# A change to a kernel

A Trainium2 kernel in Tile. Each change is traced through the code before it is run; then its result is given, and at the end why.

## The inputs

From the reference program:

~~~python
D_MODEL = 1024
BATCH = 1
SEQ = 2048
DEPTH = 1
HEAD_DIM = 64
MIX_WIDTH = D_MODEL
FOX_HEADS = (MIX_WIDTH // 2) // HEAD_DIM
SWA_Q_HEADS = (MIX_WIDTH // 2) // HEAD_DIM
SWA_KV_HEADS = 2
SWA_GROUP = SWA_Q_HEADS // SWA_KV_HEADS
WINDOW = 128
Q_BLOCK = 128
ROPE_THETA = 10000.0
RMS_EPS = 1e-6
FOX_W = FOX_HEADS * HEAD_DIM
SWA_W = SWA_Q_HEADS * HEAD_DIM
SWA_KV_W = SWA_KV_HEADS * HEAD_DIM
IN_SIZES = (FOX_W, FOX_W, FOX_W, FOX_HEADS, FOX_W, SWA_W, SWA_KV_W, SWA_KV_W, SWA_W)
IN_WIDTH = FOX_W * 4 + FOX_HEADS + SWA_W * 2 + SWA_KV_W * 2
N_META = 16
MIX_WIDTH_2 = D_MODEL
ATTN_WIDTH = MIX_WIDTH_2 // 2
HGRN_WIDTH = MIX_WIDTH_2 - ATTN_WIDTH
ATTN_HEADS = 8
ATTN_HEAD_DIM = ATTN_WIDTH // ATTN_HEADS
KV_RANK = 128
IDX_HEADS = 4
IDX_DIM = 64
TOPK_MAX = 256
HGRN_EXPAND = 128
HGRN_HEADS = HGRN_WIDTH // HGRN_EXPAND
HGRN_CHUNK = 64
REL_BUCKETS = 32
REL_MAX_DIST = 128
DN_ALPHA = (2 * DEPTH) ** 0.25
DN_BETA = (8 * DEPTH) ** -0.25
EPS = 1e-6
def setup_inputs(seed=0):
    out = dict(first_inputs(seed))
    for name, value in second_inputs(seed + 1).items():
        if name != "x":
            out[name + "_2"] = value
    return out
def setup_inputs(seed=0):
    import zlib
    import numpy as np
    out = dict(_drawn_inputs(seed))
    spreads = {}
    factors = {'sinks': 8.0,
     'meta_tokens_2': 6.66,
     'rel_bias_2': 8.0,
     'kv_norm_g_2': 8.0,
     'hgrn_norm_g_2': 2.851,
     'ln_b_2': 2.676}
    for name, (base, spread) in spreads.items():
        noise = np.random.default_rng([zlib.crc32(name.encode()), seed]).standard_normal(out[name].shape)
        drawn = base * np.exp(spread * noise) if base else spread * noise
        out[name] = __import__('jax').numpy.asarray(drawn.astype(out[name].dtype))
    for name, factor in factors.items():
        out[name] = (out[name] * factor).astype(out[name].dtype)
    return out
~~~

## The kernel

This version passes the check below. Parts that the changes do not touch are left out, as marked.

~~~python
import math
from contextlib import ExitStack
import numpy as np
import concourse.bass as bass
import concourse.tile as tile
from concourse import mybir
from concourse._compat import with_exitstack
F32 = mybir.dt.float32
F32R = mybir.dt.float32r
BF = mybir.dt.bfloat16
F16 = mybir.dt.float16
I32 = mybir.dt.int32
# ... lines 13 to 15 left out
AX = mybir.AxisListType
PSUM = bass.MemoryType.PSUM
DRAM = bass.MemoryType.DRAM
S = 2048
D = 1024
KK = D // 128
NT = S // 128
NG = S // 512
# ... lines 24 to 26 left out
NK = S + 16
TOPK = 256
LATE = -800
VA, ZA, QB, KB_, VB, ZB = 1024, 1544, 2056, 2568, 2696, 2824
def halves(c, heads):
    return [(c + 64 * h + 32 * a, 32) for a in range(2) for h in heads]
BLK1 = [("v", 0, [(VA, 256), (VB, 64), (1536, 8)]), ("v", 1, [(VA + 256, 256), (VB + 64, 64)]),
        ("ka", 0, [(512, 256)]), ("qa", 0, [(0, 256)]), ("ka", 1, [(768, 256)]), ("qa", 1, [(256, 256)]),
        ("kb", 0, halves(KB_, range(2))), ("qb", 0, halves(QB, range(4))), ("qb", 1, halves(QB, range(4, 8))),
        ("z", 0, [(ZA, 256)]), ("z", 1, [(ZA + 256, 256)]), ("z", 2, [(ZB, 256)]), ("z", 3, [(ZB + 256, 256)])]
SEL2 = [("kc", [(896, 68), (512, 128)]), ("qi", [(640, 256)])]
BLK2 = [("fh", [(1988, 256)]), ("fh", [(2244, 256)]), ("gh", [(3012, 256)]), ("gh", [(3268, 256)]),
        ("ga", [(964, 256)]), ("ga", [(1220, 256)]), ("qh", [(1476, 256)]), ("qh", [(1732, 256)]),
        ("qa", [(0, 256)]), ("qa", [(256, 256)]), ("ih", [(2500, 256)]), ("ih", [(2756, 256)])]
PST = 2
# ... lines 42 to 47 stand in the diff
ACAP, DCAP = 9, 12
LEVELS = (64, 32, 16, 8, 4, 2, 1)
BATCHES = [((2, 3, 4, 5, 6, 7), (8, 9, 10)), ((11, 12, 13), (14, 15))]
# ... lines 51 to 56 left out
def mix(a, b):
    x = [((k + 0.5) / len(l), f) for l in (a, b) for k, f in enumerate(l)]
    return [f for _, f in sorted(x, key=lambda t: t[0])]
def weave(main, side, lo=0.0, hi=1.0):
    n, m, done = len(main), len(side), 0
    for i, f in enumerate(main):
        f()
        x = ((i + 1) / n - lo) / (hi - lo)
        while done < m and done < x * m:
            side[done]()
            done += 1
    for f in side[done:]:
        f()
def consts(K):
# ... lines 71 to 74 left out
    K.idf = p.tile([128, 128], F32, name="idf")
    nc.vector.tensor_scalar(K.idf, jp, 0.0, None, op0=ALU.is_equal)
    K.idb = p.tile([128, 128], BF, name="idb")
    nc.vector.tensor_scalar(K.idb, jp, 0.0, None, op0=ALU.is_equal)
    K.idh = p.tile([128, 128], F16, name="idh")
    nc.vector.tensor_scalar(K.idh, jp, 0.0, None, op0=ALU.is_equal)
    js = p.tile([128, 128], I32, name="js")
    nc.gpsimd.iota(js, pattern=[[1, 128]], base=-127, channel_multiplier=1)
    K.jr = p.tile([128, 128], F32R, name="jr")
    nc.vector.tensor_scalar(K.jr, js, 0.0, None, op0=ALU.is_equal)
    K.jb = p.tile([128, 128], BF, name="jb")
    nc.vector.tensor_scalar(K.jb, js, 0.0, None, op0=ALU.is_equal)
    K.mR2 = p.tile([128, 256], BF, name="mR2")
    nc.vector.tensor_scalar(K.mR2[:, :128], jp, 0.0, NEG, op0=ALU.is_le, op1=ALU.mult)
    nc.vector.tensor_scalar(K.mR2[:, 128:], jp, 0.0, NEG, op0=ALU.is_gt, op1=ALU.mult)
    K.mT2 = p.tile([128, 256], BF, name="mT2")
    nc.vector.tensor_scalar(K.mT2[:, :128], jp, 0.0, NEG, op0=ALU.is_lt, op1=ALU.mult)
    nc.vector.tensor_scalar(K.mT2[:, 128:], jp, 0.0, NEG, op0=ALU.is_ge, op1=ALU.mult)
    K.mR = K.mR2[:, 128:]
    K.mT = K.mT2[:, :128]
    K.ones = p.tile([128, 128], F32, name="ones")
    nc.vector.memset(K.ones, 1.0)
    K.mhalf = p.tile([128, 16], F32, name="mhalf")
    nc.vector.memset(K.mhalf, -0.5)
    K.sc = p.tile([128, KK], F32, name="sc")
    for n in ("hs", "hinv", "xs", "xinv", "os", "oinv", "as_", "ainv", "ows", "owinv", "cs", "cinv", "gs", "ginv"):
        setattr(K, n, p.tile([128, 1], F32, name=n))
    for n in ("fq", "fk", "fc", "fci", "sq", "sk", "sc_", "sci", "dq", "dk", "dc", "dci"):
        setattr(K, n, p.tile([128, 2], F32, name=n))
    K.hn, K.xn, K.clim = (p.tile([128, 1], F32, name=n) for n in ("hn", "xn", "clim"))
    K.shift = p.tile([128, 1], F32, name="shift")
    nc.vector.memset(K.shift, SHIFT)
# ... lines 107 to 113 stand in the diff
    K.zrow = [p.tile([128, 4, 66], F16, name=f"zrow{i}") for i in range(2)]
    for z in K.zrow:
        nc.vector.memset(z, 0.0)
def rsqrt(K, out, ssq, n, eps, pool):
# ... lines 118 to 120 left out
    nc.gpsimd.tensor_tensor(out, t, K.mhalf[:ssq.shape[0], :ssq.shape[1]], op=ALU.pow)
def pow2(K, pool, pp, am, s, inv, tag="y"):
    nc = K.nc
    a = pool.tile([128, 1], F32, name="p2a", tag="p2a")
    nc.vector.tensor_reduce(a, am, axis=AX.X, op=ALU.max)
# ... lines 126 to 131 left out
    nc.vector.tensor_scalar(c.bitcast(I32), b.bitcast(I32), 0x7F800000, None, op0=ALU.bitwise_and)
# ... lines 133 to 135 left out
def absmax(K, out, x):
    K.nc.vector.tensor_reduce(out, x, axis=AX.X if len(x.shape) == 2 else AX.XY, op=ALU.max, apply_absolute_value=True)
def times(K, pool, name, *xs):
    nc = K.nc
    t = pool.tile([128, 1], F32, name=name, tag=name)
    a = xs[0]
    for b in xs[1:]:
# ... lines 143 to 154 stand in the diff
def score_scale(K, q, k, c, ci):
    nc = K.nc
    nc.vector.tensor_tensor(c, q, k, op=ALU.mult)
    nc.vector.reciprocal(ci, c)
def load_w(K, pool, pp, src, off, n, hinv, tag="pp", dst=None, names="", raws=None):
    nc = K.nc
    raws = [None] * 4 if raws is None else [raws[:, b, :, :n] for b in range(4)]
    am = pool.tile([128, 4], F32, name="wam", tag="wam" + names)
    for b in range(4):
        if raws[b] is None:
# ... lines 165 to 195 stand in the diff
        return load_w(K, pool, pp, *todo.pop(0)[:4], tag=tag) if todo else None
    if nxt:
        todo.pop(0)
    nxt = nxt or load()
    for b in blocks:
        if callable(b):
            b()
        else:
            cur, nxt = nxt, load()
            b[4](*cur)
# ... lines 206 to 211 left out
        nc.tensor.matmul(ps, lhsT=whi, rhs=hhi[:, kk, :], start=kk == 0, stop=False)
        nc.tensor.matmul(ps, lhsT=whi, rhs=hlo[:, kk, :], start=False, stop=False)
        nc.tensor.matmul(ps, lhsT=wlo, rhs=hhi[:, kk, :], start=False, stop=kk == KK - 1)
# ... lines 215 to 219 left out
        nc.tensor.matmul(ps, lhsT=hhi[:, kk, s], rhs=whi, start=kk == 0, stop=False)
        nc.tensor.matmul(ps, lhsT=hhi[:, kk, s], rhs=wlo, start=False, stop=False)
        nc.tensor.matmul(ps, lhsT=hlo[:, kk, s], rhs=whi, start=False, stop=kk == KK - 1)
def split2(K, hi, lo, src, scale=1.0):
    nc = K.nc
    nc.scalar.activation(hi, src, AF.Copy, scale=scale)
    nc.vector.scalar_tensor_tensor(lo, src, scale, f32(hi) if hi.dtype == F32R else hi, op0=ALU.mult, op1=ALU.subtract)
def rows64(d, h, r0, nh, c0, n, m=64):
# ... lines 228 to 232 left out
    hi = sp.tile([128, 512], F16, name="ehi")[:rows, :m]
    lo = sp.tile([128, 512], F16, name="elo")[:rows, :m]
# ... lines 235 to 238 left out
def heads_k(dA, dB, h, nh, c0, n, r0=0, m=64):
    return [rows64(d, h, r0, nh, c0, n, m) for d in (dA, dB)], [rows64(dB, h, 64 + r0, nh, c0, n, m)]
def heads_q(dA, dB, h, nh, c0, n, r0=0, m=64):
    return [rows64(dA, h, r0, nh, c0, n, m), rows64(dB, h, 64 + r0, nh, c0, n, m)], [rows64(dB, h, r0, nh, c0, n, m)]
def prologue(K, A, h):
    nc, tc = K.nc, K.tc
    with ExitStack() as s2:
        prw = s2.enter_context(tc.tile_pool(name="prw", bufs=1, reuse_waits="tile"))
        pre = s2.enter_context(tc.tile_pool(name="pre", bufs=2, reuse_waits="tile"))
# ... lines 248 to 255 left out
        def normal(g):
            xt = []
            for t in range(4):
# ... lines 259 to 261 left out
                jk = pre.tile([128, D], BF, name="jk", bufs=1)
# ... lines 263 to 300 left out
        nc.vector.tensor_scalar(G, G, K.hs, None, op0=ALU.mult)
# ... lines 302 to 315 left out
def blocks1(K, A, h, sp, wp, er, ps, pso, fa, am, amb, cum):
# ... lines 317 to 321 left out
    def store_rot(o, his, los):
        rows = o.shape[0]
        hi = sp.tile([128, 512], F16, name="ehi")[:rows]
        lo = sp.tile([128, 512], F16, name="elo")[:rows]
        nc.scalar.copy(hi, o)
        nc.gpsimd.tensor_tensor(lo, o, hi, op=ALU.subtract)
        for t, ds in ((hi, his), (lo, los)):
# ... lines 329 to 345 stand in the diff
                    p = ps.tile([128, 512], F32, name="pp")
                    mm3_T(K, p, w, c * 128, h[g])
                    to = heads_q(K.d_qA, K.d_qB, c0 * 4 + c * 2, 2, g * 512, 512) if kind == "qa" else \
                        heads_k(K.d_kA, K.d_kB, c0 * 4 + c * 2, 2, g * 512, 512)
# ... lines 350 to 364 stand in the diff
                p = [ps.tile([128, 512], F32, name="pp")[:m] for _ in range(2)]
                for a in range(2):
                    mm3_T(K, p[a], w, a * m, h[g])
                tb = [table(g, a)[:m] for a in range(2)]
                for a in range(2):
                    x, y = (sp.tile([128, 512], F32, name="ra", tag="ra", bufs=4)[:m] for _ in range(2))
                    nc.vector.scalar_tensor_tensor(x, p[a], inv[:m], tb[0], op0=ALU.mult, op1=ALU.mult)
                    nc.vector.scalar_tensor_tensor(y, p[1 - a], inv[:m], tb[1], op0=ALU.mult, op1=ALU.mult)
                    nc.gpsimd.tensor_tensor(x, x, y, op=ALU.add if a else ALU.subtract)
                    store_rot(x, *(heads_q(K.d_qbA, K.d_qbB, c0 * 4, 4, g * 512, 512, 32 * a, 32) if kind == "qb" else
# ... lines 375 to 383 stand in the diff
                rows = slice(t * 128, (t + 1) * 128)
                v = er.tile([128, 320], F32, name="er", tag="er")
                if kind == "z":
                    e = er.tile([128, 256], F32, name="th", tag="th")
# ... lines 388 to 394 stand in the diff
                nc.vector.tensor_reduce(am[:, 4 * c0:4 * c0 + 4, t], v[:, :256].rearrange("p (h d) -> p h d", h=4),
                                        axis=AX.X, op=ALU.max, apply_absolute_value=True)
                absmax(K, amb[:, c0, t:t + 1], v[:, 256:])
                nc.sync.dma_start(K.d_v[rows, c0 * 256:c0 * 256 + 256], v[:, :256])
                nc.sync.dma_start(K.d_vb[rows, c0 * 64:c0 * 64 + 64], v[:, 256:])
                if c0 == 0:
                    nc.vector.tensor_scalar(fa[:, t, :], p[:, 320:328], inv, None, op0=ALU.mult)
            if kind == "v" and c0 == 1:
                fox_gates(K, A, sp, pso, fa, am, cum, "spo")
                v_prep(K, sp, K.d_v, 512, 8, NT, K.d_vf, K.vscl)
                vs = sp.tile([128, 2], F32, name="vsclb", bufs=1)
                scale_of(K, sp, pso, amb, 2, K.vinvb, vs, "spo")
                v_prep(K, sp, K.d_vb, 128, 2, NT, K.d_vbf, vs)
                absmax(K, K.bnd[:, 0:1], am.rearrange("p a b -> p (a b)"))
                absmax(K, K.bnd[:, 1:2], amb.rearrange("p a b -> p (a b)"))
        return f
    out, off = [], 0
    for kind, c0, cols in BLK1:
# ... lines 413 to 430 left out
def prod_scale(K, pool, pp, a, b, s, inv, tag):
# ... lines 432 to 436 left out
    nc.vector.scalar_tensor_tensor(inv, t[:, 1:2], 2.0 ** 15, t[:, 3:4], op0=ALU.mult, op1=ALU.mult)
def gate_blocks(K, A, sp, er, ps, pso):
    nc = K.nc
    am = sp.tile([128, 1], F32, name="cam", bufs=1)
    absmax(K, am, K.sc)
    pow2(K, sp, pso, am, K.gs, K.ginv, "spo")
    chi, clo = (er.tile([128, KK], F16, name=f"c{n}", bufs=1) for n in ("hi", "lo"))
# ... lines 444 to 450 stand in the diff
                nc.tensor.matmul(p, lhsT=hi, rhs=whi, start=kk == 0, stop=False)
                nc.tensor.matmul(p, lhsT=hi, rhs=wlo, start=False, stop=False)
                nc.tensor.matmul(p, lhsT=lo, rhs=whi, start=False, stop=kk == KK - 1)
            g, r = (er.tile([128, 320], F32, name="er", tag="er")[:1, :256] for _ in range(2))
            nc.sync.dma_start(r, ap(A["b_ada_g"], b * 256, [[256, 1], [1, 256]]))
            nc.vector.scalar_tensor_tensor(g, p, inv[:1], r, op0=ALU.mult, op1=ALU.add)
            nc.sync.dma_start(r, ap(A["g_post"], b * 256, [[256, 1], [1, 256]]))
            nc.vector.tensor_tensor(g, g, r, op=ALU.mult)
            absmax(K, K.bnd[:1, 2 + b:3 + b], g)
            nc.sync.dma_start(ap(K.d_gg, b * 256, [[256, 1], [1, 256]]), g)
# ... lines 461 to 491 left out
def scale_of(K, pool, pp, am, nh, inv, s, tag="pp"):
    nc = K.nc
    a1 = pool.tile([128, nh], F32, name="a1", tag="a1")
    nc.vector.tensor_reduce(a1, am, axis=AX.X, op=ALU.max)
# ... lines 496 to 501 left out
    nc.vector.tensor_scalar(a3.bitcast(I32), a2.bitcast(I32), 0x7F800000, None, op0=ALU.bitwise_and)
# ... lines 503 to 509 left out
def v_prep(K, pool, src, ld, nh, nt, dst, scl, tail=0, tags=("vraw", "vv")):
    nc = K.nc
    for h in range(nh):
        s = scl[:, h:h + 1]
        hc = slice(h * 64, h * 64 + 64)
        for t0 in range(0, nt, 8):
            o = tail > 0 and t0 == 0
            n = 8 + o
            raw = pool.tile([128, 9, 64], F32, name="vraw", tag=tags[0], bufs=1)
# ... lines 519 to 549 left out
    nc.scalar.activation(e, e, AF.Exp, scale=-1.0)
# ... lines 551 to 559 left out
    nc.vector.tensor_tensor_scan(c, K.ones, row, 0.0, op0=ALU.mult, op1=ALU.add)
# ... lines 561 to 563 left out
    am = sp.tile([128, 2], F32, name="cma", tag="a1")
# ... lines 565 to 569 left out
        self.K, self.pp, self.sm, self.pm = K, pp, sm, pm
# ... lines 571 to 573 left out
        self.on = {}
# ... lines 575 to 580 left out
        K = self.K
# ... lines 582 to 584 left out
        hi = self.pp.tile([128, 512], F16, name="phi")[:m, :n]
        lo = self.pp.tile([128, 512], F16, name="plo")[:m, :n]
        nc.scalar.activation(p, s, AF.Exp, scale=ci[:m], bias=K.shift[:m])
# ... lines 588 to 592 left out
        e.tensor_tensor(lo, p, hi, op=ALU.subtract)
        return hi, lo
    def max_rows(self, mx, qa):
        K = self.K
# ... lines 597 to 609 left out
    def pv(self, o, hi, lo, v, first=False, last=False):
# ... lines 611 to 615 left out
    def norm(self, po, inv, h, dst, add=None, key="on"):
        nc = self.K.nc
        r = self.sm.tile([128, 4, 1], F32, name="r")
        if add is None:
            nc.vector.reciprocal(r, po[:, :, 0:1])
        else:
            nc.vector.tensor_tensor(r, po[:, :, 0:1], add, op=ALU.add)
            nc.vector.reciprocal(r, r)
        nc.vector.tensor_scalar(r, r, inv, None, op0=ALU.mult)
        if h % 2 == 0:
            self.on[key] = self.sm.tile([128, 4, 128], F32, name=key, tag=key)
        on = self.on[key]
        c = (h % 2) * 64
        nc.vector.tensor_tensor(on[:, :, c:c + 64], po[:, :, 1:65], r.to_broadcast([128, 4, 64]), op=ALU.mult)
        if h % 2:
            nc.sync.dma_start(dst, on)
def o_rows(d, ld, g, c):
    return ap(d, g * 512 * ld + c, [[ld, 128], [128 * ld, 4], [1, 128]])
class Swa:
    def __init__(self, K, A, op, sm, ps1, pst, pso, at):
        self.K, self.op, self.sm, self.ps1, self.pst, self.pso, self.at = K, op, sm, ps1, pst, pso, at
# ... lines 637 to 645 left out
        nc.vector.tensor_scalar(self.ci, K.sci, STEPS[1], None, op0=ALU.mult)
        self.keys = {}
    def load(self, g, kv):
        K, op = self.K, self.op
        nc = K.nc
        c0 = 128 if g == 0 else 0
        kc = slice(g * 512 - 128 + c0, g * 512 + 512)
        KA = op.tile([128, 640], F16, name="sKA")
        KB = op.tile([128, 640], F16, name="sKB")
# ... lines 655 to 658 left out
        self.keys[g, kv] = KA, KB, v
    def prepare(self, g, h):
        K, op, sm = self.K, self.op, self.sm
        nc = K.nc
        if h % 4 == 0:
            self.load(g, h // 4)
        KA = self.keys[g, h // 4][0]
        QA = op.tile([128, 512], F16, name="sQA")
        QB = op.tile([128, 512], F16, name="sQB")
        qc = slice(g * 512, g * 512 + 512)
        nc.sync.dma_start(QA[:64], K.d_qbA[h, :, qc])
        nc.sync.dma_start(QB, K.d_qbB[h, :, qc])
        mx = sm.tile([128, 4], F32, name="smx")
        es = sm.tile([128, 4, 1], F32, name="es")
        def score(s):
            k0 = 128 if g == 0 and s == 0 else s * 128
            w = 128 if g == 0 and s == 0 else 256
            p = self.ps1.tile([128, 512], F32, name="p1")
            nc.tensor.matmul(p[:, :w], lhsT=QA[:64, s * 128:s * 128 + 128], rhs=KA[:64, k0:k0 + w],
                             start=True, stop=True)
            jk = sm.tile([128, 256], BF, name="jk", bufs=1)
            nc.vector.tensor_tensor_reduce(jk[:, :w], p[:, :w], K.mR2[:, 256 - w:], 1.0, self.sks[:, h:h + 1],
                                           op0=ALU.add, op1=ALU.max, accum_out=mx[:, s:s + 1])
        def rows():
            z = self.at.max_rows(mx, QA)
            nc.vector.scalar_tensor_tensor(es[:, :, 0], z[:, :, 64], STEPS[0] / STEPS[1], z[:, :, 65], op0=ALU.mult,
                                           op1=ALU.add)
            nc.scalar.activation(es, es, AF.Exp, scale=self.ci[:, h // 4:h // 4 + 1], bias=self.sk[:, h:h + 1])
        return (QA, QB, es), [lambda s=s: score(s) for s in range(4)] + [rows]
    def main(self, g, h, ops):
        K, at = self.K, self.at
        nc = K.nc
        QA, QB, es = ops
        KA, KB, v = self.keys[g, h // 4]
# ... lines 693 to 698 left out
        po = []
        def block(b):
            if b == 0:
                po.append(self.pso.tile([128, 4, 65], F32, name="spo"))
# ... lines 703 to 718 left out
        def norm():
            at.norm(po[0], K.vinvb[:, h // 4:h // 4 + 1], h, o_rows(K.d_o, D, g, 512 + h // 2 * 128), add=es, key="son")
        return [lambda: block(0), lambda: block(1), norm]
def phase_first(K, A, sk):
    nc, tc = K.nc, K.tc
    K.wbufs, K.rbufs, K.wpool = 8, 4, WPOOL[0]
    with ExitStack() as st, ExitStack() as sr:
        left = lambda s_, n: s_.enter_context(tc.tile_pool(name=n, bufs=2, reuse_waits="tile"))
        right = lambda n, b=2: sr.enter_context(tc.tile_pool(name=n, bufs=b, side="right", reuse_waits="tile"))
        hp = st.enter_context(tc.tile_pool(name="h", bufs=1, reuse_waits="tile"))
        h = [tuple(hp.tile([128, KK, 512], F16, name=f"h{n}{g}") for n in ("hi", "lo")) for g in range(NG)]
        wp, er = left(st, "w"), left(st, "er")
        psp = lambda n, b: sr.enter_context(tc.tile_pool(name=n, bufs=b, space=PSUM, reuse_waits="tile"))
        ps = psp("pp", 2)
        pro = prologue(K, A, h)
        next(pro)
        nxt = load_w(K, wp, ps, A["w_in"], 0, sum(n for _, n in BLK1[0][2]), K.hinv)
# ... lines 736 to 738 left out
        op, pp, sm = right("fxo"), right("fxp", 3), right("fxs")
        ps1, pst, pso = psp("fxp1", 2), psp("fxpt", PST), psp("fxpo", 1)
        fa = er.tile([128, NT, 8], F32, name="fa", bufs=1)
        am = er.tile([128, 8, NT], F32, name="am", bufs=1)
        amb = er.tile([128, 2, NT], F32, name="amb", bufs=1)
        ones_rows(K, er)
# ... lines 745 to 764 stand in the diff
                p = ps1.tile([128, 512], F32, name="p1")
                nc.tensor.matmul(p[:, :w], lhsT=QA[:69, s * 128:s * 128 + 128], rhs=KA[:69, u * 512:u * 512 + w],
                                 start=True, stop=not last)
                if last:
                    nc.tensor.matmul(p[:, w - 128:w], lhsT=K.idb, rhs=K.mR, start=False, stop=True)
                nc.vector.tensor_reduce(mu[:, s, u:u + 1], p[:, :w], axis=AX.X, op=ALU.max)
            def rows():
                mx = sm.tile([128, 4], F32, name="mx")
                nc.vector.tensor_reduce(mx, mu, axis=AX.X, op=ALU.max)
                at.max_rows(mx, QA)
            steps = [lambda s=s, u=u: score(s, u) for s in range(4) for u in range(g + 1)] + [rows]
            return (KA, KB, QA, QB, v), steps
        def main(g, h, ops):
            KA, KB, QA, QB, v = ops
            po = pso.tile([128, 4, 65], F32, name="po")
            def block(j):
                s0 = max(0, j - 4 * g)
                c0 = s0 * 128
                ks = slice(j * 128, (j + 1) * 128)
                p = pst.tile([128, 512], F32, name="pst")
                nc.tensor.matmul(p[:, c0:], lhsT=KA[:69, ks], rhs=QA[:69, c0:], start=True, stop=False)
                diag = j >= 4 * g
                nc.tensor.matmul(p[:, c0:], lhsT=KB[:, ks], rhs=QB[:, c0:], start=False, stop=not diag)
                if diag:
                    nc.tensor.matmul(p[:, s0 * 128:s0 * 128 + 128], lhsT=K.idb, rhs=K.mT, start=False, stop=True)
                hi, lo = at.weights(p[:, c0:], K.fci[:, h // 4:h // 4 + 1])
                for s in range(s0, 4):
# ... lines 792 to 812 stand in the diff
        ep = sk.enter_context(tc.tile_pool(name="early", bufs=1, reuse_waits="tile"))
        so = sk.enter_context(ExitStack())
        wp = so.enter_context(tc.tile_pool(name="ow", bufs=1, reuse_waits="tile"))
        os_ = so.enter_context(tc.tile_pool(name="os", bufs=1, reuse_waits="tile"))
        sop = right("swo")
        sw = Swa(K, A, sop, sm, ps1, pst, pso, at)
        whi, wlo = load_wo(K, wp, A["w_out"], os_, ps, "pp")
# ... lines 820 to 822 left out
        E = Early(K, A, ep, os_, ps)
        def out1(t, ps, tag="pp"):
            rows = slice(t * 128, (t + 1) * 128)
            z = os_.tile([128, D], F32, name="z", bufs=2)
            nc.sync.dma_start(z, K.d_z[rows])
            o = os_.tile([128, D], F32, name="o", bufs=3)
            nc.sync.dma_start(o, K.d_o[rows])
            nc.gpsimd.tensor_tensor(z, o, z, op=ALU.mult)
            oT = out_T(K, os_, ps, z, K.os, tag)
            x = z
            nc.sync.dma_start(x, A["x"][rows])
            ss = os_.tile([128, 2], F32, name="ss", bufs=2)
            for b in range(2):
                y = out_half(K, ps, oT, whi, wlo, b, tag)
                c = slice(b * 512, b * 512 + 512)
                nc.vector.tensor_scalar(o[:, c], y, oinv, None, op0=ALU.mult)
                jk = os_.tile([128, 512], BF, name="jk")
                nc.scalar.activation(jk, o[:, c], AF.Square, accum_out=ss[:, b:b + 1])
            rs = os_.tile([128, 1], F32, name="rs", bufs=2)
            nc.vector.tensor_tensor(rs, ss[:, 0:1], ss[:, 1:2], op=ALU.add)
            rsqrt(K, rs, rs, D, 1e-6, os_)
            nc.vector.scalar_tensor_tensor(o, o, rs, gg, op0=ALU.mult, op1=ALU.mult)
            nc.gpsimd.tensor_tensor(o, o, x, op=ALU.add)
            nc.sync.dma_start(K.d_x1[rows], o)
            last.append((o, t))
            if len(last) > 1:
                E.split(K, ps, *last.pop(0), tag)
        last = []
        def finish(ps, tag):
            for t in range(S // 128 - 4, S // 128):
# ... lines 853 to 865 stand in the diff
    hi = pool.tile([128, KK, D], F16, name="wohi")
    lo = pool.tile([128, KK, D], F16, name="wolo")
    am = pool.tile([128, KK], F32, name="woam")
    for j in range(2):
        for k in range(KK):
            raw = rp.tile([128, D], F32, name="raw", tag="z" if tag == "pp" else "xr", bufs=2 if tag == "pp" else 1)
            nc.sync.dma_start(raw, src[k * 128:(k + 1) * 128])
# ... lines 873 to 880 left out
def out_T(K, sp, pt, o, s, tag="pp", n=4, bs=range(2)):
    nc = K.nc
    hi = sp.tile([128, KK, 128], F16, name="oThi")
    lo = sp.tile([128, KK, 128], F16, name="oTlo")
# ... lines 885 to 891 left out
def out_half(K, py, oT, whi, wlo, b, tag="pp", ks=range(KK)):
    nc = K.nc
    hi, lo = oT
# ... lines 895 to 904 left out
        self.h = {g: tuple(pool.tile([128, KK, 512], F16, name=f"x1{n}{g}") for n in ("hi", "lo")) for g in range(NG - 1)}
# ... lines 906 to 918 left out
        nc.vector.tensor_scalar(K.xs, K.xs, 0.5, None, op0=ALU.mult)
        nc.vector.tensor_scalar(K.xinv, K.xinv, 2.0, None, op0=ALU.mult)
        nc.vector.tensor_scalar(K.xn, K.xs, 0.25, None, op0=ALU.mult)
        nc.vector.tensor_scalar(mhi, mt, K.xs, None, op0=ALU.mult)
        nc.vector.scalar_tensor_tensor(mlo, mt, K.xs, mhi, op0=ALU.mult, op1=ALU.subtract)
# ... lines 924 to 938 left out
        nc.vector.tensor_scalar(gkv, gkv, K.cs, None, op0=ALU.mult)
# ... lines 940 to 944 left out
            b, us, ui = (pool.tile([128, 1], F32, name=f"{n}{k}") for k in ("am", "s", "i"))
# ... lines 946 to 956 left out
        wi = pool.tile([128, NT, 4], F32, name="wi")
        am = pool.tile([128, 8, NT + 1], F32, name="am2")
        nc.gpsimd.memset(am, 0.0)
        self.mhi, self.mlo, self.bd, self.lb, self.l1, self.gkv, self.up = mhi, mlo, bd, lb, l1, gkv, up
        self.wi, self.am = wi, am
    def split(self, K, ps, x, t, tag="pp"):
# ... lines 963 to 968 left out
def phase_proj2(K, A, E, finish):
    nc, tc = K.nc, K.tc
    K.wbufs, K.rbufs, K.wpool = 6, 4, WPOOL[1]
    with ExitStack() as st:
        hp = st.enter_context(tc.tile_pool(name="h2", bufs=1, side="right", reuse_waits="tile"))
        sp = st.enter_context(tc.tile_pool(name="s2", bufs=2, side="right", reuse_waits="tile"))
        ss = st.enter_context(ExitStack())
        wsel = ss.enter_context(tc.tile_pool(name="wsel", bufs=1, side="right", reuse_waits="tile"))
        s1 = ss.enter_context(tc.tile_pool(name="set1", bufs=2, side="right", reuse_waits="tile"))
        ps = st.enter_context(tc.tile_pool(name="ps2", bufs=3, space=PSUM, reuse_waits="tile"))
# ... lines 979 to 981 left out
        h[NG - 1] = tuple(hp.tile([128, KK, 512], F16, name=f"h{n}") for n in ("hi", "lo"))
        finish(psc, "psc")
        wp = st.enter_context(tc.tile_pool(name="w2", bufs=2, reuse_waits="tile"))
        tk = st.enter_context(tc.tile_pool(name="tk", bufs=1, reuse_waits="tile"))
        mhi, mlo, bd, lb, l1, gkv, up, wi, am = E.mhi, E.mlo, E.bd, E.lb, E.l1, E.gkv, E.up, E.wi, E.am
# ... lines 987 to 990 left out
        for kind, cols in SEL2 + BLK2:
# ... lines 992 to 994 left out
            p = ps.tile([128, 512], F32, name="pp")[:m, :16]
# ... lines 996 to 1001 left out
            p = ps.tile([128, 512], F32, name="pp")[:68]
# ... lines 1003 to 1019 left out
        def latent(p, m, col, inv):
            (wk, ki), (wv, vi) = up
            sq = s1.tile([128, 512], F32, name="sq", bufs=1)[:, :m]
# ... lines 1023 to 1050 left out
            for t in range(tn):
# ... lines 1052 to 1056 left out
                v = sp.tile([128, 512], F32, name="ev2", tag="ee")[:tw]
                nc.scalar.activation(v, pv, AF.Copy, scale=vi[:tw])
                nc.vector.tensor_reduce(am[:tw, :, col // 128 + t], v.rearrange("p (h d) -> p h d", h=8), axis=AX.X,
# ... lines 1060 to 1070 stand in the diff
                        if kind == "fh":
                            p = meta_T(w, cc, 128)
                            fe = sp.tile([128, 16], F32, name="fm")
                            nc.scalar.activation(fe, p, AF.Sigmoid, scale=inv)
                            forget(fe, (c0 - 1988 + cc) // 128)
                            nc.sync.dma_start(K.d_f[c0 - 1988 + cc:c0 - 1988 + cc + 128, S:], fe)
                        for g in range(NG):
# ... lines 1078 to 1084 left out
                            nc.scalar.activation(e, p, AF.Sigmoid if kind == "fh" else AF.Silu, scale=inv)
                            d, r0 = (K.d_f, c0 + cc - 1988) if kind == "fh" else (K.d_qh, c0 + cc - 1476)
                            if kind == "fh":
                                forget(e, r0 // 128)
                            else:
# ... lines 1090 to 1095 stand in the diff
                    e = sp.tile([128, 256], F32, name="er")[:16]
                    nc.scalar.activation(e, p, AF.Copy, scale=inv[:16])
                    nc.sync.dma_start(K.d_i[S:, c0 - 2500:c0 - 2500 + 256], e)
                for t in range(NT):
                    p = ps.tile([128, 512], F32, name="pp")[:, :256]
                    mm3_R(K, p, w, h[t // 4], slice((t % 4) * 128, (t % 4) * 128 + 128))
                    e = sp.tile([128, 256], F32, name="er")
                    rows = slice(t * 128, t * 128 + 128)
                    if kind == "ih":
# ... lines 1105 to 1113 stand in the diff
                        nc.sync.dma_start(K.d_z2[rows, z0:z0 + 256], e)
            return f
        for i in range(2):
            const_rows(K, K.d_k2A, 8, 64 + i, sp, STEPS[i], f"c2{i}")
        def w_of(cols):
            return A["w_in_2"], offs[cols[0][0]], sum(n for _, n in cols), K.xinv
        wsl = []
        for i, (_, cols) in enumerate(SEL2):
# ... lines 1122 to 1129 stand in the diff
            set1(g)
            index.load(g)
            for i in range(max(2, 4 * g), 4 * g + 4):
                index.scores(i)
        scale_of(K, s1, pt, am, 8, K.vinv, K.vscl, "pt0")
        v_prep(K, s1, K.d_v2, 512, 8, NT, K.d_vf2, K.vscl, tail=16, tags=("sq", "cT"))
        absmax(K, bd[:, 0:1], am.rearrange("p a b -> p (a b)"))
# ... lines 1137 to 1143 left out
        tk2 = st.enter_context(tc.tile_pool(name="tk2", bufs=1, side="right", reuse_waits="tile"))
# ... lines 1145 to 1149 left out
class Index:
# ... lines 1151 to 1157 left out
    def scores(self, i):
        K, sc, KI, wi = self.K, self.sc, self.KI, self.wi
# ... lines 1160 to 1193 left out
def select(K, tk, tiles, batches, late):
# ... lines 1195 to 1204 left out
    fc, cn, lim, sg, u = (st(n, F32) for n in ("fc", "cn", "lim", "sg", "u"))
# ... lines 1206 to 1299 left out
class Hgrn:
    def __init__(self, K, A, st, py):
        nc, tc = K.nc, K.tc
        self.K, self.py = K, py
        self.cp = cp = st.enter_context(tc.tile_pool(name="hgc", bufs=1, side="right", reuse_waits="tile"))
        self.lp = st.enter_context(tc.tile_pool(name="hgl", bufs=2, side="right", reuse_waits="tile"))
        self.sp = st.enter_context(tc.tile_pool(name="hgs", bufs=1, side="right", reuse_waits="tile"))
# ... lines 1307 to 1356 left out
    def chunk(self, t):
# ... lines 1358 to 1379 left out
        for li, m in enumerate(LEVELS):
            nb = 256 // m
            v4 = lambda x: x.rearrange("p h (n a m) -> p (h n) a m", a=2, m=m)
            X = sp.tile([128, 4, 128], F32, name="X", bufs=2)
            if m > 1:
                E = sp.tile([128, 4, 128], F32, name="E", bufs=2)
                bv, ev = v4(b), v4(E)
                ref = bv[:, :, 0, m - 1:m].to_broadcast([128, nb, m])
                nc.gpsimd.tensor_tensor(ev[:, :, 0], ref, bv[:, :, 0], op=ALU.subtract)
                nc.vector.tensor_tensor(ev[:, :, 1], bv[:, :, 1], ref, op=ALU.subtract)
                nc.scalar.activation(E, E, AF.Exp)
                nc.gpsimd.tensor_tensor(v4(X)[:, :, 0], v4(k)[:, :, 0], ev[:, :, 0], op=ALU.mult)
                nc.vector.tensor_tensor(v4(X)[:, :, 1], v4(q)[:, :, 1], ev[:, :, 1], op=ALU.mult)
            else:
                nc.gpsimd.tensor_copy(v4(X)[:, :, 0], v4(k)[:, :, 0])
# ... lines 1395 to 1401 stand in the diff
            else:
                d4 = lambda x: x.rearrange("p h (n m) -> p h n m", m=m)
                nc.vector.copy_predicated(Ts.rearrange("p h (n a m) -> p h n a m", a=2, m=m)[:, :, :, 1],
                                          d4(self.mk[:, li, None, :].to_broadcast([128, 4, 64])), d4(p))
        qb = sp.tile([128, 4, 128], F32, name="X", bufs=2)
        nc.scalar.activation(qb, b, AF.Exp)
        nc.gpsimd.tensor_tensor(qb, qb, q, op=ALU.mult)
        po = self.py.tile([128, 512], F32, name="y")
# ... lines 1410 to 1417 left out
        sq = sp.tile([128, 512], F32, name="sq", tag="E", bufs=2)
# ... lines 1419 to 1448 left out
def phase_dsa(K, A, out):
    nc, tc = K.nc, K.tc
    with ExitStack() as st:
        op = st.enter_context(tc.tile_pool(name="dso", bufs=2, reuse_waits="tile"))
        pp = st.enter_context(tc.tile_pool(name="dsp", bufs=3, reuse_waits="tile"))
        sm = st.enter_context(tc.tile_pool(name="dss", bufs=2, reuse_waits="tile"))
        cp = st.enter_context(tc.tile_pool(name="dsc", bufs=1, side="right", reuse_waits="tile"))
        os_ = st.enter_context(tc.tile_pool(name="gs", bufs=1, side="right", reuse_waits="tile"))
        wp = st.enter_context(tc.tile_pool(name="gw", bufs=1, reuse_waits="tile"))
        ps1 = st.enter_context(tc.tile_pool(name="dsp1", bufs=2, space=PSUM, reuse_waits="tile"))
        pst = st.enter_context(tc.tile_pool(name="dspt", bufs=3, space=PSUM, reuse_waits="tile"))
        pso = st.enter_context(tc.tile_pool(name="dspo", bufs=1, space=PSUM, reuse_waits="tile"))
        py = st.enter_context(tc.tile_pool(name="dspy", bufs=2, space=PSUM, reuse_waits="tile"))
        at = Att(K, pp, sm, ps1, 0.85, 0.6)
# ... lines 1463 to 1576 left out
            def norm():
                at.norm(po, K.vinv[:, h:h + 1], h, o_rows(K.d_a, D, g, h // 2 * 128), key=f"on{g % 2}")
# ... lines 1579 to 1741 left out
~~~

## The check

Each version is built for the chip and then run in the instruction-level simulator with its race detector on. The run must end, and the outputs must be finite and agree with the reference within bounds. A version can fail by a data race, a semaphore race, a deadlock, NaN or inf, wrong values, a read of memory that it has not written, or a refusal by the build. The simulator fills memory that was never written with NaN and refuses most reads of bytes that still belong to an earlier tile. Tile gives a tile its slot at its first write; tiles of one tag take their slots in the order in which the code first writes them, while other ready work may be reordered; a deadlock over slots is found when the kernel is built. The race detector takes semaphore waits and drains, with what follows from them, as order. Queue order serves between TensorE's matmuls and transposes, except in the row-tile case below; on another engine it does not order a compute instruction's write after an earlier compute instruction's read, whatever the distance. It also counts as data races, when nothing orders them, two engines on one PSUM bank and 32-partition quadrant, reads included; two matmuls from different row tiles of one tiling mode into one bank and quadrant; and two Pool instructions in which different Q7 cores both read or both write the same 16 partitions, the cores being counted from each operand's start partition. A wait on an engine's compute instruction covers its earlier compute instructions. Most reads of SBUF or PSUM bytes last written under another tensor's name are refused, padding included.

## Change 1, to the kernel above

~~~diff
--- before.py
+++ after.py
@@ -42,6 +42,7 @@
 COUNT = ((106, 250), (95, 60))
 WPOOL = (True, True)
 OFF = 3000
+AHEAD = 2
 MODPE = (2, 5)
 CH = (5, 18)
 O2 = (112, 14, 216, 22, 318)
@@ -107,7 +108,7 @@
     K.xss = p.tile([128, NT], F32, name="xss")
     K.bnd = p.tile([128, 8], F32, name="bnd")
     nc.vector.memset(K.bnd, 0.0)
-    K.zm = p.tile([128, 64], F32, name="zm")
+    K.zm = p.tile([128, 4], F32, name="zm")
     K.vinv = p.tile([128, 8], F32, name="vinv")
     K.vscl = p.tile([128, 8], F32, name="vscl")
     K.vinvb = p.tile([128, 2], F32, name="vinvb")
@@ -143,12 +144,10 @@
         nc.vector.tensor_scalar(t, a, b, None, op0=ALU.mult)
         a = t
     return t
-def norm_scale(K, pool, sq, f, s, lim=None):
+def norm_scale(K, pool, rn, f, s, lim=None):
     nc = K.nc
     b = pool.tile([128, 1], F32, name="nsb", tag="nsb")
-    nc.vector.tensor_scalar(b, sq, 512.0, 1e-30, op0=ALU.mult, op1=ALU.max)
-    nc.gpsimd.tensor_tensor(b, b, K.mhalf[:, :1], op=ALU.pow)
-    nc.vector.tensor_scalar(b, b, f, 2.0 ** 20, op0=ALU.mult, op1=ALU.min)
+    nc.vector.tensor_scalar(b, rn, f, 2.0 ** 20, op0=ALU.mult, op1=ALU.min)
     if lim is not None:
         nc.vector.tensor_tensor(b, b, lim, op=ALU.min)
     nc.vector.tensor_scalar(s.bitcast(I32), b.bitcast(I32), 0x7F800000, None, op0=ALU.bitwise_and)
@@ -165,31 +164,30 @@
             raws[b] = pool.tile([128, 2, n], F32, name="wraw", tag="wraw", bufs=K.rbufs)
         raw = raws[b]
         nc.sync.dma_start(raw, ap(src, off + 2 * b * n, [[KK * n, 128], [1, 2 * n]]).rearrange("p (k n) -> p k n", k=2))
-        absmax(K, am[:, b:b + 1], raw if dst else raw.rearrange("p k n -> p (k n)"))
+        jk = pool.tile([128, 2, n], BF, name="wjk", tag="wjk", bufs=1)
+        nc.scalar.activation(jk, raw, AF.Square, accum_out=am[:, b:b + 1])
+    a = pool.tile([128, 2], F32, name="wa1", tag="wa1" + names)
+    nc.vector.tensor_reduce(a[:, 0:1], am, axis=AX.X, op=ALU.add)
+    p = pp.tile([128, 1], F32, name="wsum", tag=tag)
+    nc.tensor.matmul(p, lhsT=K.ones, rhs=a[:, 0:1], start=True, stop=True)
+    nc.vector.tensor_scalar(a[:, 1:2], p, 1e-30, None, op0=ALU.max)
     ws, wi = (pool.tile([128, 1], F32, name=t, tag=t + names) for t in ("ws", "wi"))
-    a = pool.tile([128, 2], F32, name="wa1", tag="wa1" + names)
-    nc.vector.tensor_reduce(a[:, 0:1], am, axis=AX.X, op=ALU.max)
-    nc.vector.tensor_tensor(a[:, 1:2], a[:, 0:1], a[:, 0:1], op=ALU.mult)
-    p = pp.tile([128, 2], F32, name="wsum", tag=tag)
-    nc.tensor.matmul(p, lhsT=K.ones, rhs=a, start=True, stop=True)
-    sq = (dst or pool).tile([128, 1], F32, name="wsq", tag="wsq" + names)
-    nc.vector.tensor_copy(sq, p[:, 1:2])
-    nc.vector.tensor_scalar(a[:, 0:1], p[:, 0:1], 1e-20, 2.0 ** -14, op0=ALU.max, op1=ALU.mult)
-    nc.vector.tensor_scalar(wi.bitcast(I32), a[:, 0:1].bitcast(I32), 0x7F800000, None, op0=ALU.bitwise_and)
-    nc.vector.reciprocal(ws, wi)
+    rn = (dst or pool).tile([128, 1], F32, name="wrn", tag="wrn" + names)
+    nc.gpsimd.tensor_tensor(rn, a[:, 1:2], K.mhalf[:, :1], op=ALU.pow)
+    nc.vector.tensor_scalar(wi, rn, 2.0 ** 15, None, op0=ALU.mult)
+    nc.vector.tensor_scalar(ws.bitcast(I32), wi.bitcast(I32), 0x7F800000, None, op0=ALU.bitwise_and)
+    nc.vector.reciprocal(wi, ws)
     w = []
     for raw in raws:
         hi = (dst or pool).tile([128, 2, n], F16, name="whi", tag="whi" + names, bufs=4 if names else K.wbufs)
         lo = (dst or pool).tile([128, 2, n], F16, name="wlo", tag="wlo" + names, bufs=4 if names else K.wbufs)
-        if K.wpool:
-            nc.vector.tensor_scalar(raw, raw, ws, None, op0=ALU.mult)
-            nc.scalar.copy(hi, raw)
-            nc.gpsimd.tensor_tensor(lo, raw, hi, op=ALU.subtract)
-        else:
-            nc.scalar.activation(hi, raw, AF.Copy, scale=ws)
-            nc.vector.scalar_tensor_tensor(lo, raw, ws, hi, op0=ALU.mult, op1=ALU.subtract)
+        nc.scalar.activation(hi, raw, AF.Copy, scale=ws)
+        (nc.gpsimd if K.wpool else nc.vector).scalar_tensor_tensor(lo, raw, ws, hi, op0=ALU.mult, op1=ALU.subtract)
         w.append((hi, lo))
-    return w, times(K, dst or pool, "winv" + names, wi, hinv), sq
+    return w, times(K, dst or pool, "winv" + names, wi, hinv), rn
+def norm_bound(K, rn, f, out):
+    K.nc.vector.tensor_scalar(out, rn, f, 2.0 ** -13, op0=ALU.mult, op1=ALU.mult)
+    K.nc.vector.reciprocal(out, out)
 def stream(K, pool, pp, blocks, tag="pp", nxt=None):
     todo = [b for b in blocks if not callable(b)]
     def load():
@@ -329,17 +327,17 @@
             for d in ds:
                 nc.sync.dma_start(d, t)
     def heads(kind, c0):
-        def f(w, inv, sq):
+        def f(w, inv, rn):
             q, k, c, ci = (x[:, c0:c0 + 1] for x in (K.fq, K.fk, K.fc, K.fci))
             if kind == "qa":
                 lim = wp.tile([128, 1], F32, name="lim", tag="lim")
                 nc.vector.reciprocal(lim, k)
-                norm_scale(K, wp, sq, times(K, wp, "hn8", K.hn, 8.0), q, times(K, wp, "lim2", lim, K.clim))
+                norm_scale(K, wp, rn, times(K, wp, "hn8", K.hn, 8.0), q, times(K, wp, "lim2", lim, K.clim))
                 score_scale(K, q, k, c, ci)
                 cum_rows(K, sp, cum, c, c0)
                 inv = times(K, wp, "inv8", inv, 0.125, q)
             else:
-                norm_scale(K, wp, sq, K.hn, k)
+                norm_scale(K, wp, rn, K.hn, k)
                 inv = times(K, wp, "inv8", inv, k)
             for c in range(2):
                 for g in range(NG):
@@ -350,15 +348,15 @@
                     evac_T(K, sp, p, *to, inv)
         return f
     def rotated(kind, c0, m):
-        def f(w, inv, sq):
+        def f(w, inv, rn):
             q, k, c, ci = (x[:, c0:c0 + 1] for x in (K.sq, K.sk, K.sc_, K.sci))
             if kind == "kb":
                 angles(K, A, sp)
-                norm_scale(K, wp, sq, K.hn, k)
+                norm_scale(K, wp, rn, K.hn, k)
                 nc.vector.tensor_copy(K.sk[:, 1:2], k)
                 inv = times(K, wp, "inv8", inv, k)
             else:
-                norm_scale(K, wp, sq, times(K, wp, "hn8", K.hn, 8.0), q)
+                norm_scale(K, wp, rn, times(K, wp, "hn8", K.hn, 8.0), q)
                 score_scale(K, q, k, c, ci)
                 inv = times(K, wp, "inv8", inv, 0.125, q)
             for g in range(NG):
@@ -375,9 +373,10 @@
                                    heads_k(K.d_kbA, K.d_kbB, 0, 2, g * 512, 512, 32 * a, 32)))
         return f
     def values(kind, c0, n):
-        def f(w, inv, sq):
+        def f(w, inv, rn):
             if kind == "z":
                 half = times(K, wp, "half", inv, 0.5)
+                norm_bound(K, rn, K.hn, K.zm[:, c0:c0 + 1])
             for t in range(NT):
                 p = ps.tile([128, 512], F32, name="pp")[:, :n]
                 mm3_R(K, p, w, h[t // 4], slice((t % 4) * 128, (t % 4) * 128 + 128))
@@ -388,7 +387,6 @@
                     nc.scalar.activation(e, p, AF.Tanh, scale=half)
                     nc.vector.tensor_scalar(e, e, 1.0, half, op0=ALU.add, op1=ALU.mult)
                     nc.vector.tensor_tensor(v[:, :256], e, p, op=ALU.mult)
-                    absmax(K, K.zm[:, 16 * c0 + t:16 * c0 + t + 1], v[:, :256])
                     nc.sync.dma_start(K.d_z[rows, c0 * 256:c0 * 256 + 256], v[:, :256])
                     continue
                 nc.scalar.activation(v, p[:, :320], AF.Copy, scale=inv)
@@ -444,7 +442,7 @@
     nc.vector.tensor_scalar(chi, K.sc, K.gs, None, op0=ALU.mult)
     nc.vector.scalar_tensor_tensor(clo, K.sc, K.gs, chi, op0=ALU.mult, op1=ALU.subtract)
     def block(b):
-        def f(w, inv, sq):
+        def f(w, inv, rn):
             p = ps.tile([128, 512], F32, name="pp")[:1, :256]
             for kk in range(KK):
                 (whi, wlo), (hi, lo) = (x[:, kk % 2] for x in w[kk // 2]), (x[:, kk:kk + 1] for x in (chi, clo))
@@ -745,20 +743,26 @@
         cum = er.tile([128, 128], F32, name="cum", bufs=1)
         B = blocks1(K, A, h, sp, wp, er, ps, pso, fa, am, amb, cum)
         at = Att(K, pp, sm, ps1, 0.85, 0.8)
+        keys = {}
         def prepare(g, h):
             n = (g + 1) * 512
-            KA = op.tile([128, S], F16, name="KA")[:, :n]
-            KB = op.tile([128, S], F16, name="KB")[:, :n]
-            QA = op.tile([128, 512], F16, name="QA")
-            QB = op.tile([128, 512], F16, name="QB")
-            v = op.tile([128, NT, 129], F16, name="v")[:, :4 * g + 4]
+            q = "q" if g else "q0"
+            QA = op.tile([128, 512], F16, name="QA", tag=q + "A")
+            QB = op.tile([128, 512], F16, name="QB", tag=q + "B")
             qc = slice(g * 512, g * 512 + 512)
             nc.sync.dma_start(QA[:69], K.d_qA[h, :, qc])
-            nc.sync.dma_start(KA[:69], K.d_kA[h, :, :n])
-            nc.sync.dma_start(KB, K.d_kB[h, :, :n])
+            if g:
+                KA = op.tile([128, S], F16, name="KA")
+                KB = op.tile([128, S], F16, name="KB")
+                v = op.tile([128, NT, 129], F16, name="v")
+                nc.sync.dma_start(KA[:69, :n], K.d_kA[h, :, :n])
+                nc.sync.dma_start(KB[:, :n], K.d_kB[h, :, :n])
+                keys[h] = KA, KB, v
+            KA, KB, v = keys[h]
             nc.sync.dma_start(QB, K.d_qB[h, :, qc])
-            nc.sync.dma_start(v, K.d_vf[h][:, :4 * g + 4])
-            mu = sm.tile([128, 4, 4], F32, name="mu")[:, :, :g + 1]
+            if g:
+                nc.sync.dma_start(v[:, :4 * g + 4], K.d_vf[h][:, :4 * g + 4])
+            mu = sm.tile([128, 4, 4], F32, name="mu", tag="mu" if g else "mu0")[:, :, :g + 1]
             def score(s, u):
                 last = u == g
                 w = (s + 1) * 128 if last else 512
@@ -792,21 +796,31 @@
                     c = slice((s - s0) * 128, (s - s0) * 128 + 128)
                     at.pv(po[:, s], hi[:, c], lo[:, c], v[:, j], first=j == 0 and s == 0, last=j == 4 * g + s)
             def norm():
-                at.norm(po, K.vinv[:, h:h + 1], h, o_rows(K.d_o, D, g, h // 2 * 128))
+                at.norm(po, K.vinv[:, h:h + 1], h, o_rows(K.d_o, D, g, h // 2 * 128), key=f"on{g % 2}")
             return [lambda j=j: block(j) for j in range(4 * g + 4)] + [norm]
+        def steps_of(h0, h1):
+            return [(g, h) for h in range(h0, h1) for g in (1, 0)] + [(g, h) for g in (2, 3) for h in range(h0, h1)]
         def units(steps, swa=None):
-            nxt, side = prepare(*steps[0])
-            weave(side, [])
+            ready, before = [], []
+            for i in range(AHEAD if steps[0][0] < 2 else 1):
+                x, side = prepare(*steps[i])
+                ready.append(x)
+                weave(side, [])
             for i, (g, h) in enumerate(steps):
-                cur, side, more = nxt, [], []
-                if i + 1 < len(steps):
-                    nxt, side = prepare(*steps[i + 1])
+                side, more = [], []
+                if len(ready) < (1 if g > 1 else AHEAD) + 1 and i + len(ready) < len(steps):
+                    g1, h1 = steps[i + len(ready)]
+                    if g1 < 2 or len(ready) < 2:
+                        x, side = prepare(g1, h1)
+                        ready.append(x)
                 for g2, h2 in swa[i] if swa else ():
                     nsw, s3 = sw.prepare(g2, h2)
-                    more += s3 + sw.main(g2, h2, nsw)
-                weave(main(g, h, cur), mix(side, more) if more else side, 0.1, 0.75)
+                    more += mix(s3, before)
+                    before = sw.main(g2, h2, nsw)
+                weave(main(g, h, ready.pop(0)), mix(side, more) if more else side, 0.1, 0.75)
+            weave(before, [])
         gt = gate_blocks(K, A, sp, er, ps, pso)
-        stream(K, wp, pso, [*B[:4], lambda: units([(g, h) for g in range(NG) for h in range(4)]),
+        stream(K, wp, pso, [*B[:4], lambda: units(steps_of(0, 4)),
                            *(x for i in range(4) for x in (B[4 + i], gt[i])), B[8], s2.close, *B[9:]], "spo", nxt)
         prod_scale(K, er, ps, K.bnd[:, 0:2], K.zm, K.os, K.oinv, "pp")
         st.close()
@@ -853,13 +867,12 @@
                 out1(t, ps, tag)
             E.split(K, ps, *last.pop(0), tag)
             so.close()
-        for g in range(NG):
+        steps = steps_of(4, 8)
+        for x, tiles in ((slice(0, 8), range(8)), (slice(8, 12), range(8, 12)), (slice(12, 16), ())):
             with tc.high_priority(offset=OFF):
-                steps = [(g, h) for h in range(4, 8)]
-                units(steps, [[(g, 2 * h - 8), (g, 2 * h - 7)] for g, h in steps])
-            if g < NG - 1:
-                for t in range(4 * g, 4 * g + 4):
-                    out1(t, ps)
+                units(steps[x], [[(g, 2 * h - 8), (g, 2 * h - 7)] for g, h in steps[x]])
+            for t in tiles:
+                out1(t, ps)
     return E, finish
 def load_wo(K, pool, src, rp, pp, tag):
     nc = K.nc
@@ -1060,11 +1073,11 @@
                                         op=ALU.max, apply_absolute_value=True)
                 nc.sync.dma_start(K.d_v2[col + t * 128:col + t * 128 + tw], v)
         def set2(kind, c0):
-            def f(w, inv, sq):
+            def f(w, inv, rn):
                 if kind in ("qa", "fh", "qh"):
                     if kind == "qa":
                         q, k, c, ci = (x[:, c0 // 256:c0 // 256 + 1] for x in (K.dq, K.dk, K.dc, K.dci))
-                        norm_scale(K, wp, sq, times(K, wp, "xn8", K.xn, 8.0), q)
+                        norm_scale(K, wp, rn, times(K, wp, "xn8", K.xn, 8.0), q)
                         score_scale(K, q, k, c, ci)
                         inv = times(K, wp, "inv8", inv, 0.125, q)
                     for cc in (0, 128):
@@ -1090,6 +1103,9 @@
                                 nc.gpsimd.tensor_scalar(e, e, 128.0 ** -0.5, None, op0=ALU.mult)
                             nc.sync.dma_start(d[r0:r0 + 128, gc], e)
                     return
+                z0 = c0 - 964 if kind == "ga" else 512 + c0 - 3012
+                if kind != "ih":
+                    norm_bound(K, rn, K.xn, K.zm[:, z0 // 256:z0 // 256 + 1])
                 if kind == "ih":
                     p = ps.tile([128, 512], F32, name="pp")[:16, :256]
                     mm3_R(K, p, w, (mhi, mlo), slice(0, 16))
@@ -1105,9 +1121,7 @@
                         nc.scalar.activation(e, p, AF.Copy, scale=inv)
                         nc.sync.dma_start(K.d_i[rows, c0 - 2500:c0 - 2500 + 256], e)
                     else:
-                        z0 = c0 - 964 if kind == "ga" else 512 + c0 - 3012
                         nc.scalar.activation(e, p, AF.Silu, scale=inv)
-                        absmax(K, K.zm[:, z0 // 16 + t:z0 // 16 + t + 1], e)
                         if kind == "gh":
                             e2 = e.rearrange("p (h d) -> p h d", h=2)
                             nc.gpsimd.tensor_tensor(e2, e2, gn[:, None, :].to_broadcast([128, 2, 128]), op=ALU.mult)
@@ -1122,8 +1136,8 @@
             raws = s1.tile([128, 4, 2, 256], F32, name="sraw", bufs=1)
             wsl.append(load_w(K, wsel, pt, *w_of(cols), tag="pt0", dst=wsel, names=f"s{i}", raws=raws))
         ik, iq = (sp.tile([128, 1], F32, name=n, bufs=1) for n in ("ik", "iq"))
-        for x, (_, inv, sq) in zip((ik, iq), wsl):
-            norm_scale(K, s1, sq, K.xn, x)
+        for x, (_, inv, rn) in zip((ik, iq), wsl):
+            norm_scale(K, s1, rn, K.xn, x)
             nc.vector.tensor_tensor(x, x, inv, op=ALU.mult)
         index = Index(K, s1, psc, wi)
         for g in range(NG):
@@ -1395,7 +1409,7 @@
                 nc.vector.tensor_tensor(v4(X)[:, :, 1], v4(q)[:, :, 1], v4(fT)[:, :, 1], op=ALU.mult)
             p = self.py.tile([128, 4, 64], F32, name="pl", tag="y")
             for h in range(4):
-                nc.tensor.matmul(p[:, h], lhsT=X[:, h], rhs=X[:, h].rearrange("p (n a m) -> p n a m", a=2, m=m)[:, :, 1],
+                nc.tensor.matmul(p[:64 if m == 64 else 128, h], lhsT=X[:, h, :64 if m == 64 else 128], rhs=X[:, h].rearrange("p (n a m) -> p n a m", a=2, m=m)[:, :, 1],
                                  start=True, stop=True)
             if m == 64:
                 nc.vector.tensor_copy(Ts[:64, :, 64:], p[:64])
~~~

### Trace

1. Hunks in order.
- `AHEAD = 2`: prefetch depth.
- `K.zm`: 64 columns become 4.
- `norm_scale`: takes `rn`, drops the `pow`.
- `load_w`: ScalarE `Square` with `accum_out` into `am`; new `wjk` (bufs=1), `wrn`; PSUM `wsum` [128,1]; `lo` by `scalar_tensor_tensor` on GpSimd; new `norm_bound`.
- `heads`, `rotated`, `gate_blocks`, SEL2 loop: `sq` renamed `rn`.
- `values`, `set2`: `norm_bound` writes `K.zm`; `absmax` removed.
- `prepare`: tags `qA/qB`, `q0A/q0B`, `mu/mu0`; `keys[h]` shared by g=1 and g=0.
- `norm`: key `on{g % 2}`.
- `steps_of`, `units`: new order, `ready` list, SWA `main` delayed through `before`.
- Final loop: slices 0:8, 8:12, 12:16 with `out1`.
- `Hgrn.chunk`: 64 output partitions when m == 64.

2. Scales in `load_w`. `rn` = (sum of squares of the block)^-0.5. `ws` is the power of two at or below 2^15·`rn`. Every |w| is at most the block norm, so |w·ws| ≤ 32768, inside fp16. `nc.vector.reciprocal(wi, ws)` restores the inverse. The four columns of `am` are written by the four `accum_out` before the reduce. The old `sq·512` was also a bound on a column's sum of squares, so `K.hn` keeps its meaning in `norm_scale`.

3. Engine legality. `WPOOL = (True, True)`, so `scalar_tensor_tensor(lo, raw, ws, hi, ...)` runs on GpSimd. All four operands are in SBUF and start at partition 0 with 128 partitions, so each Q7 core stays on its own 16. Whether GpSimd accepts this instruction with a pointer scalar, the Trainium skill does not say; a refusal remains possible. `tensor_scalar(a[:, 1:2], p, ...)` reads PSUM on VectorE with one PSUM input, which is allowed.

4. `K.zm`. First phase: `c0` 0..3 writes columns 0..3 before `prod_scale`. Second phase: "ga" gives z0 = 0, 256 and "gh" gives 512, 768, so columns 0..3 again. The early `return` keeps "qa", "fh", "qh" away. The body of `prod_scale` is left out.

5. `units(steps_of(0, 4))`. Steps: (1,0),(0,0),(1,1),(0,1),(1,2),(0,2),(1,3),(0,3),(2,0..3),(3,0..3). The prologue prepares steps 0 and 1.
- i=0..5: `len(ready)` 2 < 3, prepares step i+2 (g1 < 2).
- i=6: step 8 has g1=2 and `len(ready)`=2, skipped; ready falls to 1.
- i=7: ready 1, prepares step 8.
- i=8..14: threshold 2, ready 1, prepares i+1. i=15: none.
`ready.pop(0)` always yields step i, and `keys[h]` is set by (1,h) before (0,h) reads it.

6. Slots of `KA`, `KB`, `v` (pool `fxo`, bufs=2). Does the deeper prefetch need a third? Head 0 takes the first, head 1 (i=0) the second. Head 2 is prepared at i=2, after main(0,0) at i=1, the last reader of head 0. At i=7, (2,0) needs head 2's slot, last read at i=5. `qA`: (1,1) at i=0 beside (1,0); (1,2) at i=2 after (1,0) is done. `q0A`: (0,1) at i=1 beside (0,0); (0,2) at i=3. Two live at most in every tag. For g=0, `KA[:69, :512]` and `v[:, j]`, j 0..3, lie inside the 1024 columns and 8 blocks loaded for g=1.

7. `on` pairing in FoX. Norm order (1,h),(0,h),(1,h+1),(0,h+1): the even head allocates `on1` or `on0`, the odd head of the same g fills the other half and stores. For g=2, 3 the heads run in order. The key separates the interleaved groups.

8. SWA order in the final loop, slice 0:8. Steps (1,4),(0,4),(1,5),(0,5),... give `swa` = [(1,0),(1,1)], [(0,0),(0,1)], [(1,2),(1,3)], [(0,2),(0,3)], [(1,4),(1,5)], [(0,4),(0,5)], [(1,6),(1,7)], [(0,6),(0,7)]. Mains keep this order one unit late, so even and odd heads under `key="son"` stay adjacent.

9. SWA key tiles. `if h % 4 == 0: self.load(g, h // 4)` allocates `sKA`, `sKB` from `sop = right("swo")`, whose default is `b=2`, and neither tile names `bufs`. Loads: A = keys[1,0] at i=0, B = keys[0,0] at i=1, C = keys[1,1] at i=4, D = keys[0,1] at i=5. A is last read by main(1,3), B by main(0,3). C therefore needs A's slot and D needs B's.

10. Is C traced before A's last reader? At i=2, `before` ends as main(1,3); it is mixed with the steps of (0,2) at i=3 and emitted in that trip's `weave`. C's load is traced at i=4, after it. At i=3, `before` ends as main(0,3), emitted in the weave of i=4; D's load is at i=5. A is released before C and B before D, so no cycle forms.

11. Slices 8:12 and 12:16. Swa for g=2: (0,1),(2,3),(4,5),(6,7). keys[2,0] at i=0, keys[2,1] at i=2 takes the slot of the older tile, finished in the previous `units` by `weave(before, [])`. Two slots suffice.

12. `sQA`, `sQB`, `es` (bufs=2). `sw.prepare` traces its loads inside the `for g2, h2` loop, before the `weave`. At i=0: Q(1,0), Q(1,1) fill both slots; main(1,0) runs in this weave. At i=1: Q(0,0) takes Q(1,0)'s slot. Q(0,1) needs Q(1,1)'s slot, whose reader main(1,1) is traced later, in this trip's weave. Three tiles are live in trace order. Is it a cycle? main(1,1) needs Q(1,1), A and the `spo` slot, none of which needs Q(0,1). The load of Q(0,1) gets its slot at first write and other ready work may pass it. In `more`, the scores of (0,1) come after `mix(s3, before)` holding main(1,1). `es` is first written in `rows`: es(0,0) and es(0,1) both after norm(1,1). No cycle is shown.

13. Shared helper tiles. `at.max_rows` returns `z`, consumed inside `rows`; its lines and the use of `K.zrow` are left out. `ps1` tiles are written and reduced within one step. The FoX loads for step i+2 are traced before the SWA loads and depend only on earlier trips.

14. `out1` reads `K.d_o[rows]`. Tiles 0..7 follow slice 0:8, which covers g=0, 1 for FoX heads 4..7 and all SWA heads, the last through `weave(before, [])`. Tiles 8..11 follow g=2; `finish` follows g=3. Every row is stored before it is loaded.

15. Hgrn. For m=64, `p[:64, h]` is written and only `p[:64]` is read; `lhsT` [128,64] matches 64 output partitions.

16. Space. Per partition: `q0A`, `q0B` add 4 KiB, the second `on` tag 4 KiB, `wjk` about 1.6 KiB. The total cannot be formed from the printed lines.

17. Weighing. No printed line shows a certain fault. Open risks, in the order met: refusal of the GpSimd `scalar_tensor_tensor` or of the added 10 KiB, a slot deadlock around step 12, precision lost to the looser norm bounds. The riskiest new access is the early load of `sQA` for the second head, closed by `more += mix(s3, before)`, which places the releasing main ahead of that head's scores. The forecast is a pass, with a build refusal as the main alternative.

Verdict before the run: it passes the check (chance of passing: 52 in 100).

### Result

The version was refused by the build.

~~~text
ValueError: I-411: Engine Pool is invalid for TensorScalarPtr instruction. Must be DVE. A scalar_tensor_tensor runs only on the Vector engine (DVE), and the compiler refuses the program. Use nc.vector.scalar_tensor_tensor
  line 1753, in kernel: build(tc, aps, out)
  line 1695, in build: phase_proj2(K, A, *phase_first(K, A, sk))
  line 733, in phase_first: nxt = load_w(K, wp, ps, A["w_in"], 0, sum(n for _, n in BLK1[0][2]), K.hinv)
  line 185, in load_w: (nc.gpsimd if K.wpool else nc.vector).scalar_tensor_tensor(lo, raw, ws, hi, op0=ALU.mult, op1=ALU.subtract)
~~~

## Trying a fix

Step 3, repeated in step 17, left this open: I-411 refuses `scalar_tensor_tensor` on Pool, reached at line 185 from line 733's `load_w`, because `K.wpool` is true. A repair can keep legal Pool work there: scale `raw` on VectorE, then subtract with the `tensor_tensor` that Pool accepted before the change.

~~~diff
--- before.py
+++ after.py
@@ -183,5 +183,9 @@
         lo = (dst or pool).tile([128, 2, n], F16, name="wlo", tag="wlo" + names, bufs=4 if names else K.wbufs)
         nc.scalar.activation(hi, raw, AF.Copy, scale=ws)
-        (nc.gpsimd if K.wpool else nc.vector).scalar_tensor_tensor(lo, raw, ws, hi, op0=ALU.mult, op1=ALU.subtract)
+        if K.wpool:
+            nc.vector.tensor_scalar(raw, raw, ws, None, op0=ALU.mult)
+            nc.gpsimd.tensor_tensor(lo, raw, hi, op=ALU.subtract)
+        else:
+            nc.vector.scalar_tensor_tensor(lo, raw, ws, hi, op0=ALU.mult, op1=ALU.subtract)
         w.append((hi, lo))
     return w, times(K, dst or pool, "winv" + names, wi, hinv), rn
~~~

Both instructions stood on these engines in the passing kernel. `ws` is a power of two, so `hi` and `lo` keep their intended values, and Tile makes the in-place scaling wait for ScalarE's read of `raw`. No tile is added. The refusal came early in the build, so a space overflow, a slot deadlock or a fault of the new bounds could still be hidden behind it; the traced slot orders close, and a pass is more likely than not. Chance of passing: 75 in 100.

The patched version passed the check.

The pass confirms that Pool's `tensor_tensor` on the scaled `raw` builds and agrees with the reference, though the patched version was not run on a chip. For the check it cures the fault; it gives up the fused Pool instruction and adds a VectorE scaling that must wait for ScalarE's read of `raw`. The new attention order, norm bounds and tiles passed only together, so none of them is proven alone.

## Why change 1 failed

The deciding rule comes from the message: the builder accepts a `scalar_tensor_tensor` on the Vector engine only. Before the change the `if K.wpool:` branch protected these lines: it scaled `raw` on VectorE and left GpSimd a plain `tensor_tensor`, while the fused form stood in the `else` branch on `nc.vector`.

On a chip. The build refuses this version, so no program exists and nothing reaches a chip.

The trace in hindsight. Step 3 reached the line and left it open: "a refusal remains possible." It checked memory space and start partitions, not whether the engine has the instruction. Step 17 listed this refusal first among the open risks, yet forecast a pass. Its sentence "No printed line shows a certain fault" was false: the printed `load_w` line is refused whenever `K.wpool` is true.

The printed code pointed the other way. Every printed `scalar_tensor_tensor` in the passing kernel is on `nc.vector`, and the removed branch spent three instructions where the `else` branch spent two. That is strong evidence, not proof, and the line runs before every slot question in steps 5 to 12.

The conclusion of step 12 holds: the patched version keeps the same attention code and built without a slot deadlock. Step 16 overstates `wjk`: the widest printed block has n = 256 + 64 + 8 = 328, so the tile takes 2 · 328 · 2 = 1312 bytes per partition, about 1.3 KiB, not 1.6. The added space fitted in the build of the patched version.

To carry over. When a change issues a `scalar_tensor_tensor` on any engine but `nc.vector`, whether moved there or new, expect a refusal: the builder accepts that instruction on the Vector engine only. Where a flag selects the engine, evaluate the flag first. Legal operand memories do not show that the engine has the instruction.
